# A change to a kernel

A Trainium2 kernel in Tile for eight cores. Each change is traced through the code before it is run; then its result is given, and at the end why.

## The inputs

From the reference program:

~~~python
D_MODEL = 1024
BATCH = 1
SEQ = 2048
DEPTH = 1
CHUNK = 64
Q_BLOCK = 128
N_MIXERS = 3
D_FF = 4 * D_MODEL
EPS = 1e-6
A_HEADS = 8
A_HEAD_DIM = D_MODEL // (2 * A_HEADS)
A_V_DIM = 2 * A_HEAD_DIM
POOL_WINDOWS = (2, 4, 8, 16)
POOL_GROUP = D_MODEL // len(POOL_WINDOWS)
C_HEADS = 8
C_HEAD_DIM = D_MODEL // C_HEADS
C_KV_HEADS = 2
IDX_HEADS = 8
IDX_DIM = 64
TOPK_MAX = 256
C_SPLIT_SIZES = (C_HEADS * C_HEAD_DIM, C_KV_HEADS * C_HEAD_DIM, C_KV_HEADS * C_HEAD_DIM,
                 IDX_HEADS * IDX_DIM, IDX_DIM, IDX_HEADS)
C_IN = sum(C_SPLIT_SIZES)
kernel_name = "hybrid_diffattn_pool_dsa_trunk"
_drawn_inputs = setup_float32
def setup_float32(seed: int = 0) -> dict:
    key = jax.random.key(0)
    ks = jax.random.split(key, 24)
    f32 = jnp.float32
    nA, nB, nC = _n_layers_of(0), _n_layers_of(1), _n_layers_of(2)
    def w(k, shape, fan_in, gain=1.0):
        return jax.random.normal(k, shape, f32) * (gain * fan_in ** -0.5)
    def g(k, shape):
        return 1.0 + 0.02 * jax.random.normal(k, shape, f32)
    def lam(k, shape):
        return 0.1 * jax.random.normal(k, shape, f32)
    return {
        "x": jax.random.normal(ks[0], (BATCH, SEQ, D_MODEL), f32),
        "norm1_g": g(ks[1], (DEPTH, D_MODEL)),
        "norm2_g": g(ks[2], (DEPTH, D_MODEL)),
        "a_w_in": w(ks[3], (nA, D_MODEL, 3 * D_MODEL), D_MODEL),
        "a_q_norm_g": g(ks[4], (nA, A_HEAD_DIM)),
        "a_k_norm_g": g(ks[5], (nA, A_HEAD_DIM)),
        "a_lambda_q1": lam(ks[6], (nA, A_HEAD_DIM)),
        "a_lambda_k1": lam(ks[7], (nA, A_HEAD_DIM)),
        "a_lambda_q2": lam(ks[8], (nA, A_HEAD_DIM)),
        "a_lambda_k2": lam(ks[9], (nA, A_HEAD_DIM)),
        "a_subln_g": g(ks[10], (nA, A_V_DIM)),
        "a_w_out": w(ks[11], (nA, A_HEADS * A_V_DIM, D_MODEL), A_HEADS * A_V_DIM, 0.5),
        "b_w_group": w(ks[12], (nB, len(POOL_WINDOWS), POOL_GROUP, POOL_GROUP), POOL_GROUP),
        "b_scale": g(ks[13], (nB, D_MODEL)),
        "c_w_in": w(ks[14], (nC, D_MODEL, C_IN), D_MODEL),
        "c_q_norm_g": g(ks[15], (nC, C_HEAD_DIM)),
        "c_k_norm_g": g(ks[16], (nC, C_HEAD_DIM)),
        "c_w_out": w(ks[17], (nC, C_HEADS * C_HEAD_DIM, D_MODEL), C_HEADS * C_HEAD_DIM, 0.5),
        "mlp_w1": w(ks[18], (DEPTH, D_MODEL, D_FF), D_MODEL),
        "mlp_w2": w(ks[19], (DEPTH, D_FF, D_MODEL), D_FF, 0.5),
    }
def setup_float32(seed=0):
    import zlib
    import numpy as np
    out = dict(_drawn_inputs(seed))
    spreads = {}
    factors = {'norm1_g': 3.651,
     'norm2_g': 4.854,
     'a_q_norm_g': 7.743,
     'a_k_norm_g': 6.673,
     'a_lambda_q1': 5.427,
     'a_lambda_k2': 8.0,
     'a_subln_g': 6.43}
    for name, (base, spread) in spreads.items():
        noise = np.random.default_rng([zlib.crc32(name.encode()), seed]).standard_normal(out[name].shape)
        drawn = base * np.exp(spread * noise) if base else spread * noise
        out[name] = __import__('jax').numpy.asarray(drawn.astype(out[name].dtype))
    for name, factor in factors.items():
        out[name] = (out[name] * factor).astype(out[name].dtype)
    return out
def setup_inputs():
    return {k: jnp.asarray(v).astype(jnp.bfloat16) for k, v in setup_float32(0).items()}
~~~

## The kernel

This version passes the check below.

~~~python
from contextlib import ExitStack
import concourse.bass as bass
import concourse.tile as tile
from concourse import mybir
from concourse.kernels.custom_comms.mesh import (
    tile_mesh_allgather_device,
    tile_mesh_alltoall_device,
)
from concourse.masks import make_identity
F32 = mybir.dt.float32
BF = mybir.dt.bfloat16
FH = mybir.dt.float16
AF = mybir.ActivationFunctionType
OP = mybir.AluOpType
AX = mybir.AxisListType
GROUPS = [list(range(8))]
EPS = 1e-6
NEG = -1.0e30
OFFLOAD = {}
PBUFS = 24
def input_shard_spec():
    return {}
def kernel(tc, ins, outs):
    nc = tc.nc
    x = ins["x"][0]
    w_in = ins["a_w_in"][0].rearrange("(t p) f -> p t f", p=128)
    w_out = ins["a_w_out"][0].rearrange("(t p) f -> p t f", p=128)
    w1d = ins["mlp_w1"][0].rearrange("(t p) f -> p t f", p=128)
    w2d = ins["mlp_w2"][0].rearrange("(t p) f -> p t f", p=128)
    out = outs[0][0]
    es = ExitStack()
    pid = nc.scalar.partition_id()
    with es, tc.manual_schedule(engines={mybir.EngineType.Pool}):
        cp = es.enter_context(tc.sbuf_pool(name="const", bufs=1))
        wp = es.enter_context(tc.sbuf_pool(name="wts", bufs=1))
        qes = ExitStack()
        qp = qes.enter_context(tc.sbuf_pool(name="qkv", bufs=1))
        nc.scalar.preload_act_table_set("natural_log_exp_and_others")
        xT = qp.tile([128, 8, 2048], BF, name="xT")
        wqt = qp.tile([128, 4, 384], F32, name="raw", bufs=2)
        wq = wqt[:].rearrange("p a b -> p (a b)").bitcast(BF).rearrange("p (t f) -> p t f", f=384)
        ws = qp.tile([128, 8, 384], FH, name="ws")
        g1 = cp.tile([128, 8], BF, name="g1")
        xres = cp.tile([128, 2, 1024], BF, name="xres")
        nc.scalar.dma_start(
            out=xres[:, 0:1, :], in_=x.rearrange("(b q) f -> q b f", b=2)[bass.ds(pid * 128, 128), 0:1, :]
        )
        nc.scalar.dma_start(
            out=xres[:, 1:2, :], in_=x.rearrange("(b q) f -> q b f", b=2)[bass.ds(pid * 128, 128), 1:2, :]
        )
        for j in range(3):
            nc.scalar.dma_start(
                out=wq[:, :, j * 128 : (j + 1) * 128],
                in_=w_in[:, :, bass.ds(pid * 128 + j * 1024, 128)],
            )
        nc.sync.dma_start(out=g1[:], in_=ins["norm1_g"][0].rearrange("(t p) -> p t", p=128))
        mine = cp.tile([128, 2], F32, name="mine")
        allsq = cp.tile([128, 8, 2], F32, name="allsq")
        xsq = qp.tile([128, 2, 1024], BF, name="xsq")
        for p in range(2):
            nc.scalar.activation(
                out=xsq[:, p, :], in_=xres[:, p, :], func=AF.Square, accum_out=mine[:, p : p + 1]
            )
        with tc.collective(replica_groups=GROUPS, shared_outs=[allsq[:]], sems=2) as cc:
            recv_sem, sent_sem = cc.sems
            inc = cc.remote_dma_broadcast_einops(
                allsq[:], mine[:], remote_sem=recv_sem, local_sem=sent_sem, repeat="R p f -> S p R f"
            )
            cc.wait_inc(recv_sem, inc, acquire=[allsq[:]])
            cc.wait_inc(
                sent_sem, nc.gpsimd.remote_dma_broadcast_local_sem_inc, acquire_for_writing=[mine[:]],
                block_collective=True,
            )
        sent = nc.gpsimd.memset(mine[:], 0.0)
        def load_x(a, b):
            d = nc.sync.dma_start_transpose(out=xT[:, :, a:b], in_=x[a:b, :])
            after(sent, d)
            return d
        def after(first, then):
            tc.add_manual_dep(
                then.ins, first.ins.name,
                mybir.DependencyInfo(mybir.DependencyClass.Sync, mybir.DependencyReason.DATA),
                reason="loads in the order of their need",
            )
        load_x(0, 128)
        gq = cp.tile([128, 1], BF, name="gq")
        gk = cp.tile([128, 1], BF, name="gk")
        for half in range(2):
            sl = slice(half * 64, half * 64 + 64)
            nc.gpsimd.dma_start(out=gq[sl, :], in_=ins["a_q_norm_g"].rearrange("o p -> p o"))
            nc.gpsimd.dma_start(out=gk[sl, :], in_=ins["a_k_norm_g"].rearrange("o p -> p o"))
        load_x(128, 256)
        for c in range(1, 8):
            lastx = load_x(c * 256, c * 256 + 256)
        gs = cp.tile([128, 1], BF, name="gs")
        lq = cp.tile([128, 4, 64], BF, name="lq")
        g2 = cp.tile([128, 1024], BF, name="g2")
        nc.gpsimd.dma_start(out=gs[:], in_=ins["a_subln_g"].rearrange("o p -> p o"))
        for j, n in enumerate(("a_lambda_q1", "a_lambda_k1", "a_lambda_q2", "a_lambda_k2")):
            nc.gpsimd.dma_start(out=lq[:, j, :], in_=ins[n][0].partition_broadcast(128))
        def late_loads():
            after(lastx, nc.sync.dma_start(out=g2[:], in_=ins["norm2_g"][0].partition_broadcast(128)))
        ident = cp.tile([128, 128], BF, name="ident")
        make_identity(nc, ident[:])
        identh = cp.tile([128, 128], FH, name="identh")
        nc.vector.tensor_copy(out=identh[:], in_=ident[:])
        ones = cp.tile([128, 1], BF, name="ones")
        nc.vector.memset(ones[:], 1.0)
        maskL = cp.tile([128, 128], BF, name="maskL")
        maskR = cp.tile([128, 128], BF, name="maskR")
        sel = cp.tile([128, 128], BF, name="sel")
        nc.gpsimd.memset(maskL[:], 0.0)
        nc.gpsimd.memset(maskR[:], 0.0)
        nc.gpsimd.memset(sel[:], 0.0)
        for r in (0, 64):
            nc.gpsimd.memset(maskL[r : r + 1, 0:64], 1.0)
            nc.gpsimd.memset(maskR[r : r + 1, 64:128], NEG)
            nc.gpsimd.memset(sel[r : r + 1, :], 1.0)
        epsc = cp.tile([128, 1], F32, name="epsc")
        nc.vector.memset(epsc[:], EPS)
        gqk = cp.tile([128, 1], F32, name="gqk")
        nc.vector.tensor_tensor(out=gqk[:], in0=gq[:], in1=gk[:], op=OP.mult)
        nc.vector.tensor_scalar(out=gqk[:], in0=gqk[:], scalar1=0.125, scalar2=None, op0=OP.mult)
        g1f = cp.tile([128, 8], F32, name="g1f")
        nc.vector.tensor_copy(out=g1f[:], in_=g1[:])
        for t in range(8):
            if t % 8 < 5:
                nc.vector.tensor_scalar(
                    out=ws[:, t, :], in0=wq[:, t, :], scalar1=g1f[:, t : t + 1], scalar2=None, op0=OP.mult
                )
            else:
                nc.scalar.activation(out=ws[:, t, :], in_=wq[:, t, :], func=AF.Copy, scale=g1f[:, t : t + 1])
        gsub = cp.tile([128, 1], F32, name="gsub")
        lprod = cp.tile([128, 2, 64], F32, name="lprod")
        lsum = cp.tile([128, 2], F32, name="lsum")
        lexp = cp.tile([128, 2], F32, name="lexp")
        cvec = cp.tile([128, 2], F32, name="cvec")
        def lambdas():
            nc.vector.tensor_scalar(out=gsub[:], in0=gs[:], scalar1=0.8, scalar2=None, op0=OP.mult)
            lqv = lq[:].rearrange("p (a b) d -> p a b d", b=2)
            nc.vector.tensor_tensor(out=lprod[:], in0=lqv[:, :, 0, :], in1=lqv[:, :, 1, :], op=OP.mult)
            nc.vector.tensor_reduce(out=lsum[:], in_=lprod[:], op=OP.add, axis=AX.X)
            nc.scalar.activation(out=lexp[:], in_=lsum[:], func=AF.Exp)
            nc.vector.memset(cvec[:], 1.0)
            nc.vector.scalar_tensor_tensor(
                out=cvec[:, 1:2], in0=lexp[:, 1:2], scalar=-0.2, in1=lexp[:, 0:1],
                op0=OP.add, op1=OP.subtract,
            )
        aes = ExitStack()
        at = aes.enter_context(tc.sbuf_pool(name="attn1", bufs=1, side="right"))
        psM = es.enter_context(tc.psum_pool(name="psM", bufs=2))
        psS = es.enter_context(tc.psum_pool(name="psS", bufs=2))
        psA = es.enter_context(tc.psum_pool(name="psA", bufs=2))
        qT = at.tile([128, 2048], FH, name="qT")
        kT = at.tile([128, 2048], FH, name="kT")
        vx = at.tile([128, 16, 132], BF, name="vx")
        nc.gpsimd.memset(vx[:, :, 128:129], 1.0)
        raws, ssqs = {}, {}
        rst = cp.tile([128, 4, 16], F32, name="rst")
        def rowstats():
            nc.vector.tensor_scalar(
                out=rst[:, 0, :].rearrange("p (b r) -> p b r", b=2), in0=allsq[:].rearrange("p r b -> p b r"),
                scalar1=1.0 / 1024, scalar2=EPS, op0=OP.mult, op1=OP.add,
            )
            nc.vector.tensor_scalar(out=rst[:, 1, :], in0=rst[:, 0, :], scalar1=EPS, scalar2=None, op0=OP.mult)
            nc.scalar.activation(out=rst[:, 2, :], in_=rst[:, 0, :], func=AF.Ln)
            nc.scalar.activation(out=rst[:, 3, :], in_=rst[:, 2, :], func=AF.Exp, scale=-0.5)
        def project(c):
            raw = raws[c] = qp.tile([128, 4, 384], F32, name="raw", bufs=2)
            ssq = ssqs[c] = qp.tile([128, 4, 4], F32, name="ssq", bufs=2)
            for t in range(4):
                i = c * 4 + t
                ps = psA.tile([128, 512], F32, name="acc")
                for d in range(8):
                    nc.tensor.matmul(
                        ps[:, 0:384], lhsT=xT[:, d, i * 128 : (i + 1) * 128], rhs=ws[:, d, :],
                        start=d == 0, stop=d == 7,
                    )
                nc.scalar.copy(out=raw[:, t, :], in_=ps[:, 0:384])
                sq = qp.tile([128, 256], BF, name="sq", bufs=2)
                nc.scalar.activation(out=sq[:], in_=ps[:, 0:256], func=AF.Square)
                nc.vector.tensor_reduce(
                    out=ssq[:, t, :], in_=sq[:].rearrange("p (a b) -> p a b", b=64), op=OP.add, axis=AX.X
                )
                yield
        def normalize(c):
            raw, ssq = raws[c], ssqs[c]
            st = qp.tile([128, 3, 16], F32, name="st", bufs=2)
            nc.vector.scalar_tensor_tensor(
                out=st[:, 0, :].rearrange("p (a b) -> p a b", b=4), in0=ssq[:], scalar=1.0 / 64,
                in1=rst[:, 1, c * 4 : c * 4 + 4].unsqueeze(2).broadcast_to([128, 4, 4]), op0=OP.mult, op1=OP.add,
            )
            nc.scalar.activation(out=st[:, 1, :], in_=st[:, 0, :], func=AF.Ln)
            nc.scalar.activation(out=st[:, 2, :], in_=st[:, 1, :], func=AF.Exp, scale=-0.5)
            yield
            pq = psA.tile([128, 2, 512], FH, name="acc")
            for t in range(4):
                i = c * 4 + t
                qk = qp.tile([128, 4, 64], FH, name="qk", bufs=2)
                nc.vector.tensor_tensor(
                    out=qk[:], in0=raw[:, t, 0:256].rearrange("p (a b) -> p a b", b=64),
                    in1=st[:, 2, t * 4 : t * 4 + 4].unsqueeze(2).broadcast_to([128, 4, 64]), op=OP.mult,
                )
                qkf = qk[:].rearrange("p a b -> p (a b)")
                nc.tensor.transpose(pq[:, 0, t * 128 : (t + 1) * 128], qkf[:, 0:128], identh[:])
                nc.tensor.transpose(pq[:, 1, t * 128 : (t + 1) * 128], qkf[:, 128:256], identh[:])
            nc.scalar.activation(
                out=qT[:, c * 512 : (c + 1) * 512], in_=pq[:, 0, :], func=AF.Copy, scale=gqk[:]
            )
            nc.scalar.copy(out=kT[:, c * 512 : (c + 1) * 512], in_=pq[:, 1, :])
            for t in range(4):
                nc.gpsimd.tensor_scalar(
                    out=vx[:, c * 4 + t, 0:128], in0=raw[:, t, 256:384], scalar1=rst[:, 3, c * 4 + t : c * 4 + t + 1], scalar2=None,
                    op0=OP.mult,
                )
            yield
        stages = [at.tile([128, 8, 128], BF, name=f"stage{p}") for p in range(2)]
        recv = [cp.tile([128, 8, 128], BF, name=f"recv{p}") for p in range(2)]
        P = {}
        mT = {}
        nqs = [at.tile([128, 4, 128], BF, name=f"nq{b}") for b in range(2)]
        for b in range(2):
            nc.gpsimd.memset(nqs[b][:], 0.0)
        def maxes(g):
            nq = nqs[g % 2]
            for t in range(4):
                i = 4 * g + t
                W = (i + 1) * 128
                nch = (W + 511) // 512
                cm = at.tile([128, 2, 4], F32, name="cm", bufs=2)
                nof = OFFLOAD.get(g, 0)
                if nof:
                    sb = at.tile([128, 2, 2, 512], BF, name="sb", bufs=2)
                for c in range(nch):
                    w = min(512, W - c * 512)
                    ps = [psM.tile([128, 512], F32, name="mx") for m in range(2)]
                    for m in range(2):
                        r = slice(m * 64, m * 64 + 64)
                        nc.tensor.matmul(
                            ps[m][:, 0:w], lhsT=qT[r, i * 128 : (i + 1) * 128], rhs=kT[r, c * 512 : c * 512 + w],
                            start=True, stop=True, skip_group_check=True,
                        )
                    if c == nch - 1:
                        for m in range(2):
                            r = slice(m * 64, m * 64 + 64)
                            nc.tensor.matmul(
                                ps[m][:, w - 128 : w], lhsT=maskL[r, :], rhs=maskR[r, :], start=False, stop=True,
                                skip_group_check=True,
                            )
                    if c < nof:
                        for m in range(2):
                            nc.scalar.copy(out=sb[:, c, m, :], in_=ps[m][:])
                        if c == nof - 1:
                            for k in range(1, nof):
                                nc.vector.tensor_tensor(out=sb[:, 0], in0=sb[:, 0], in1=sb[:, k], op=OP.max)
                            for h in (256, 128):
                                nc.vector.tensor_tensor(
                                    out=sb[:, 0, :, 0:h], in0=sb[:, 0, :, 0:h], in1=sb[:, 0, :, h : 2 * h], op=OP.max
                                )
                    else:
                        for m in range(2):
                            nc.vector.tensor_reduce(
                                out=cm[:, m, c : c + 1], in_=ps[m][:, 0:w], op=OP.max, axis=AX.X
                            )
                    yield
                if nof:
                    nc.vector.tensor_reduce(out=cm[:, :, nof - 1], in_=sb[:, 0, :, 0:128], op=OP.max, axis=AX.X)
                nqv = nq[:, t, :].rearrange("p (a b) -> p a b", b=64)[:, :, 0]
                nc.vector.tensor_reduce(out=nqv, in_=cm[:, :, max(0, nof - 1) : nch], op=OP.max, axis=AX.X, negate=True)
            pm = psA.tile([128, 4, 128], BF, name="acc")
            for t in range(4):
                nc.tensor.transpose(pm[:, t, :], nq[:, t, :], ident[:])
            mT[g] = at.tile([128, 4, 128], BF, name="mT", bufs=2)
            nc.scalar.copy(out=mT[g][:], in_=pm[:])
            yield
        def scores(g):
            mr = mT[g][:].rearrange("p a b -> p (a b)")
            for j in range(4 * g + 4):
                off = max(0, j - 4 * g) * 128
                ps = psS.tile([128, 2, 512], F32, name="s")
                for m in range(2):
                    r = slice(m * 64, m * 64 + 64)
                    nc.tensor.matmul(
                        ps[:, m, off:512], lhsT=kT[r, j * 128 : (j + 1) * 128],
                        rhs=qT[r, g * 512 + off : (g + 1) * 512],
                        start=True, stop=False, skip_group_check=True,
                    )
                for m in range(2):
                    r = slice(m * 64, m * 64 + 64)
                    nc.tensor.matmul(
                        ps[:, m, off:512], lhsT=sel[r, :], rhs=mr[r, off:512],
                        start=False, stop=True, skip_group_check=True,
                    )
                if j >= 4 * g:
                    for m in range(2):
                        r = slice(m * 64, m * 64 + 64)
                        nc.tensor.matmul(
                            ps[:, m, off : off + 128], lhsT=maskR[r, :], rhs=maskL[r, :],
                            start=False, stop=True, skip_group_check=True,
                        )
                pt = at.tile([128, 2, 512], BF, name="P", bufs=PBUFS)
                nc.scalar.activation(out=pt[:, :, off:512], in_=ps[:, :, off:512], func=AF.Exp)
                P[g, j] = pt
                yield
        def values(g):
            o = at.tile([128, 4, 128], F32, name="o", bufs=2)
            for t in range(4):
                i = 4 * g + t
                po = psA.tile([128, 512], F32, name="acc")
                for m in range(2):
                    for j in range(i + 1):
                        nc.tensor.matmul(
                            po[:, m * 132 : m * 132 + 129], lhsT=P[g, j][:, m, t * 128 : (t + 1) * 128],
                            rhs=vx[:, j, 0:129], start=j == 0, stop=j == i,
                        )
                    if m == 0:
                        yield
                pv = po[:, 0:264].rearrange("p (a b) -> p a b", b=132)
                rl = at.tile([128, 2], F32, name="rl", bufs=2)
                nc.vector.reciprocal(out=rl[:], in_=pv[:, :, 128])
                o1 = at.tile([128, 128], F32, name="o1", bufs=2)
                nc.vector.tensor_scalar(
                    out=o1[:], in0=pv[:, 1, 0:128], scalar1=rl[:, 1:2], scalar2=cvec[:, 1:2],
                    op0=OP.mult, op1=OP.mult,
                )
                nc.vector.scalar_tensor_tensor(
                    out=o[:, t, :], in0=pv[:, 0, 0:128], scalar=rl[:, 0:1], in1=o1[:], op0=OP.mult, op1=OP.add
                )
                yield
            osq = at.tile([128, 4, 128], F32, name="osq", bufs=1)
            nc.gpsimd.tensor_tensor(out=osq[:], in0=o[:], in1=o[:], op=OP.mult)
            ost = at.tile([128, 3, 4], F32, name="ost", bufs=2)
            nc.vector.tensor_reduce(out=ost[:, 0, :], in_=osq[:], op=OP.add, axis=AX.X)
            nc.scalar.activation(out=ost[:, 1, :], in_=ost[:, 0, :], func=AF.Ln, scale=1.0 / 128, bias=epsc[:])
            nc.scalar.activation(out=ost[:, 2, :], in_=ost[:, 1, :], func=AF.Exp, scale=-0.5)
            on = at.tile([128, 4, 128], BF, name="on", bufs=2)
            nc.gpsimd.tensor_tensor(
                out=on[:], in0=o[:], in1=ost[:, 2, :].unsqueeze(2).broadcast_to([128, 4, 128]), op=OP.mult
            )
            yield
            pot = psA.tile([128, 4, 128], BF, name="acc")
            for t in range(4):
                nc.tensor.transpose(pot[:, t, :], on[:, t, :], ident[:])
            t0 = g % 2 * 4
            nc.vector.tensor_scalar(
                out=stages[g // 2][:, t0 : t0 + 4, :], in0=pot[:], scalar1=gsub[:], scalar2=None, op0=OP.mult
            )
        wo = wp.tile([128, 8, 1024], BF, name="wo")
        w1 = [wp.tile([128, 8, 2048], BF, name="w1a"), None]
        chain = []
        late_loads()
        def load(out, in_):
            d = nc.sync.dma_start(out=out, in_=in_)
            after(chain[-2] if len(chain) >= 2 else lastx, d)
            chain.append(d)
        for j in range(4):
            load(wo[:, j * 2 : j * 2 + 2, :], w_out[:, j * 2 : j * 2 + 2, :])
        for j in range(8):
            load(w1[0][:, j, :], w1d[:, j, 0:2048])
        def a2a(p):
            tile_mesh_alltoall_device(tc, recv[p][:], stages[p][:], replica_groups=GROUPS)
        def seq(*parts):
            for q in parts:
                if callable(q):
                    q()
                else:
                    yield from q
        def together(*lanes):
            lanes = [[g, n, 0] for g, n in lanes]
            while lanes:
                lane = min(lanes, key=lambda q: q[2] / q[1])
                lane[2] += 1
                if next(lane[0], StopIteration) is StopIteration:
                    lanes.remove(lane)
        rowstats()
        together((project(0), 4))
        together((project(1), 4), (normalize(0), 2))
        together((seq(normalize(1), project(2)), 6), (maxes(0), 5))
        together((seq(normalize(2), project(3)), 6), (maxes(1), 9), (scores(0), 4))
        together((maxes(2), 13), (scores(1), 8), (seq(normalize(3), lambdas, values(0)), 12))
        qes.close()
        wp2 = es.enter_context(tc.sbuf_pool(name="wts2", bufs=1, reuse_waits="tile"))
        w1[1] = wp2.tile([128, 8, 2048], BF, name="w1b")
        for j in range(8):
            load(w1[1][:, j, :], w1d[:, j, 2048:4096])
        uT = [wp2.tile([128, 8, 128], BF, name=f"uT{p}") for p in range(2)]
        hs = [wp2.tile([128, 1024], F32, name=f"hs{p}") for p in range(2)]
        def outproj(p):
            h = hs[p]
            for c in range(2):
                py = psA.tile([128, 512], F32, name="acc")
                for t in range(8):
                    nc.tensor.matmul(
                        py[:], lhsT=recv[p][:, t, :], rhs=wo[:, t, c * 512 : (c + 1) * 512],
                        start=t == 0, stop=t == 7,
                    )
                nc.vector.tensor_tensor(
                    out=h[:, c * 512 : (c + 1) * 512], in0=py[:], in1=xres[:, p, c * 512 : (c + 1) * 512], op=OP.add
                )
            u = wp2.tile([128, 1024], BF, name="u", bufs=2)
            hst = wp2.tile([128, 4], F32, name="hst", bufs=2)
            nc.scalar.activation(out=u[:], in_=h[:], func=AF.Square, accum_out=hst[:, 0:1])
            nc.scalar.activation(out=hst[:, 1:2], in_=hst[:, 0:1], func=AF.Ln, scale=1.0 / 1024, bias=epsc[:])
            nc.scalar.activation(out=hst[:, 2:3], in_=hst[:, 1:2], func=AF.Exp, scale=-0.5)
            nc.vector.scalar_tensor_tensor(
                out=u[:], in0=h[:], scalar=hst[:, 2:3], in1=g2[:], op0=OP.mult, op1=OP.mult
            )
            return u
        def transpose_u(p, u):
            pu = psA.tile([128, 8, 128], BF, name="acc")
            for t in range(8):
                nc.tensor.transpose(pu[:, t, :], u[:, t * 128 : (t + 1) * 128], ident[:])
            nc.vector.tensor_copy(out=uT[p][:], in_=pu[:])
        def mlp1(p):
            hT = (wp2 if p == 0 else mp).tile([128, 32, 128], BF, name=f"hT{p}")
            for f in range(4):
                ph = psS.tile([128, 2, 512], F32, name="s")
                phv = ph[:].rearrange("p a (b c) -> p (a b) c", c=128)
                for j in range(8):
                    ff = f * 8 + j
                    for t in range(8):
                        nc.tensor.matmul(
                            phv[:, j, :], lhsT=w1[ff // 16][:, t, ff % 16 * 128 : (ff % 16 + 1) * 128],
                            rhs=uT[p][:, t, :], start=t == 0, stop=t == 7,
                        )
                rl2 = wp2.tile([128, 8, 128], BF, name="rl2", bufs=2)
                nc.scalar.activation(out=rl2[:], in_=phv, func=AF.Relu)
                nc.vector.tensor_tensor(out=hT[:, f * 8 : f * 8 + 8, :], in0=rl2[:], in1=rl2[:], op=OP.mult)
            return hT
        def mlp2(p, hT):
            for c in range(2):
                py = psA.tile([128, 512], F32, name="acc")
                for ff in range(32):
                    nc.tensor.matmul(
                        py[:], lhsT=hT[:, ff, :], rhs=w2[ff // 16][:, ff % 16, c * 512 : (c + 1) * 512],
                        start=ff == 0, stop=ff == 31,
                    )
                ot = mp.tile([128, 512], BF, name="ot", bufs=2)
                nc.vector.tensor_tensor(out=ot[:], in0=py[:], in1=hs[p][:, c * 512 : (c + 1) * 512], op=OP.add)
                every = mp.tile([128, 8, 512], BF, name="every", bufs=1)
                tile_mesh_allgather_device(
                    tc, every[:], ot[:], "R p f -> S p R f", replica_groups=GROUPS
                )
                nc.sync.dma_start(
                    out=out[p * 1024 : (p + 1) * 1024, c * 512 : (c + 1) * 512].rearrange(
                        "(r p) f -> p r f", p=128
                    ),
                    in_=every[:],
                )
        together((maxes(3), 17), (scores(2), 12), (seq(values(1), lambda: a2a(0)), 10))
        together((scores(3), 16), (values(2), 10))
        u0 = outproj(0)
        together((values(3), 10))
        transpose_u(0, u0)
        a2a(1)
        hT0 = mlp1(0)
        aes.close()
        mp = es.enter_context(tc.sbuf_pool(name="mlp", bufs=1, side="right", reuse_waits="tile"))
        w2 = [mp.tile([128, 16, 1024], BF, name=f"w2{k}") for k in range(2)]
        for j in range(16):
            load(w2[j // 8][:, j % 8 * 2 : j % 8 * 2 + 2, :], w2d[:, j * 2 : j * 2 + 2, :])
        transpose_u(1, outproj(1))
        hT1 = mlp1(1)
        mlp2(0, hT0)
        mlp2(1, hT1)
~~~

## The check

Each version is built for the chip and then run in the instruction-level simulator with its race detector on. The run must end, and the outputs must be finite and agree with the reference within bounds. A version can fail by a data race, a semaphore race, a deadlock, NaN or inf, wrong values, a read of memory that it has not written, or a refusal by the build. The simulator fills memory that was never written with NaN and refuses most reads of bytes that still belong to an earlier tile. Tile gives a tile its slot at its first write; tiles of one tag take their slots in the order in which the code first writes them, while other ready work may be reordered; a deadlock over slots is found when the kernel is built.

## Change 1, to the kernel above

~~~diff
--- before.py
+++ after.py
@@ -30,7 +30,7 @@
     out = outs[0][0]
     es = ExitStack()
     pid = nc.scalar.partition_id()
-    with es, tc.manual_schedule(engines={mybir.EngineType.Pool}):
+    with es, tc.manual_schedule(engines={mybir.EngineType.Pool, mybir.EngineType.PE}):
         cp = es.enter_context(tc.sbuf_pool(name="const", bufs=1))
         wp = es.enter_context(tc.sbuf_pool(name="wts", bufs=1))
         qes = ExitStack()
@@ -176,6 +176,8 @@
                         ps[:, 0:384], lhsT=xT[:, d, i * 128 : (i + 1) * 128], rhs=ws[:, d, :],
                         start=d == 0, stop=d == 7,
                     )
+                    if d in (1, 3, 5):
+                        yield
                 nc.scalar.copy(out=raw[:, t, :], in_=ps[:, 0:384])
                 sq = qp.tile([128, 256], BF, name="sq", bufs=2)
                 nc.scalar.activation(out=sq[:], in_=ps[:, 0:256], func=AF.Square)
@@ -304,6 +306,7 @@
                 yield
         def values(g):
             o = at.tile([128, 4, 128], F32, name="o", bufs=2)
+            ost = at.tile([128, 3, 4], F32, name="ost", bufs=2)
             for t in range(4):
                 i = 4 * g + t
                 po = psA.tile([128, 512], F32, name="acc")
@@ -326,15 +329,20 @@
                 nc.vector.scalar_tensor_tensor(
                     out=o[:, t, :], in0=pv[:, 0, 0:128], scalar=rl[:, 0:1], in1=o1[:], op0=OP.mult, op1=OP.add
                 )
+                if g == 3:
+                    nc.vector.scalar_tensor_tensor(
+                        out=o1[:], in0=o[:, t, :], scalar=1.0, in1=o[:, t, :], op0=OP.mult, op1=OP.mult,
+                        accum_out=ost[:, 0, t : t + 1],
+                    )
                 yield
-            osq = at.tile([128, 4, 128], F32, name="osq", bufs=1)
-            nc.gpsimd.tensor_tensor(out=osq[:], in0=o[:], in1=o[:], op=OP.mult)
-            ost = at.tile([128, 3, 4], F32, name="ost", bufs=2)
-            nc.vector.tensor_reduce(out=ost[:, 0, :], in_=osq[:], op=OP.add, axis=AX.X)
+            if g < 3:
+                osq = at.tile([128, 4, 128], F32, name="osq", bufs=1)
+                nc.gpsimd.tensor_tensor(out=osq[:], in0=o[:], in1=o[:], op=OP.mult)
+                nc.vector.tensor_reduce(out=ost[:, 0, :], in_=osq[:], op=OP.add, axis=AX.X)
             nc.scalar.activation(out=ost[:, 1, :], in_=ost[:, 0, :], func=AF.Ln, scale=1.0 / 128, bias=epsc[:])
             nc.scalar.activation(out=ost[:, 2, :], in_=ost[:, 1, :], func=AF.Exp, scale=-0.5)
             on = at.tile([128, 4, 128], BF, name="on", bufs=2)
-            nc.gpsimd.tensor_tensor(
+            (nc.gpsimd if g < 3 else nc.vector).tensor_tensor(
                 out=on[:], in0=o[:], in1=ost[:, 2, :].unsqueeze(2).broadcast_to([128, 4, 128]), op=OP.mult
             )
             yield
@@ -365,6 +373,11 @@
                     q()
                 else:
                     yield from q
+        def some(gen, n):
+            for _ in range(n):
+                if next(gen, StopIteration) is StopIteration:
+                    return
+                yield
         def together(*lanes):
             lanes = [[g, n, 0] for g, n in lanes]
             while lanes:
@@ -373,11 +386,12 @@
                 if next(lane[0], StopIteration) is StopIteration:
                     lanes.remove(lane)
         rowstats()
-        together((project(0), 4))
-        together((project(1), 4), (normalize(0), 2))
-        together((seq(normalize(1), project(2)), 6), (maxes(0), 5))
-        together((seq(normalize(2), project(3)), 6), (maxes(1), 9), (scores(0), 4))
-        together((maxes(2), 13), (scores(1), 8), (seq(normalize(3), lambdas, values(0)), 12))
+        together((project(0), 16))
+        together((project(1), 16), (normalize(0), 2))
+        p2 = project(2)
+        together((seq(normalize(1), some(p2, 7)), 9), (maxes(0), 5))
+        together((seq(p2, normalize(2)), 11), (maxes(1), 9), (scores(0), 4))
+        together((maxes(2), 13), (scores(1), 8), (seq(project(3), normalize(3), lambdas), 18), (values(0), 10))
         qes.close()
         wp2 = es.enter_context(tc.sbuf_pool(name="wts2", bufs=1, reuse_waits="tile"))
         w1[1] = wp2.tile([128, 8, 2048], BF, name="w1b")
~~~

### Trace

1. Hunks in order.
 - `manual_schedule` gains `mybir.EngineType.PE`: TensorE now issues in the order the code writes its instructions.
 - `project` yields after d = 1, 3 and 5, so a `psA` tile (tag `acc`, bufs=2) stays open across yields. Its yields go from 4 to 16.
 - `values`: `ost` is created earlier. For g == 3 a VectorE `scalar_tensor_tensor` with `accum_out` fills `ost[:, 0, t]`, using `o1` as scratch. `osq` and its reduce run only for g < 3. `on` for g == 3 moves to VectorE.
 - `some(gen, n)` is new.
 - The `together` calls are rewritten: `project(2)` is split over two calls, `project(3)` moves to the last one, and `values(0)` leaves the `seq` that held `normalize(3)` and `lambdas` to become a lane of its own.

2. Lane counts. `project` makes 4 × (3 + 1) = 16 yields and `normalize` 2. `values` makes 4 × 2 + 1 = 9 yields plus a final segment. `maxes(0)`: 4 + 1 = 5. `maxes(1)`: W = 640, 768, 896, 1024, two chunks each, 8 + 1 = 9. `maxes(2)`: W = 1152 to 1536, three chunks each, 12 + 1 = 13. `some(p2, 7)` gives 7, so 2 + 7 = 9; the remainder 16 − 7 = 9 plus 2 is 11. All match the constants in the diff.

3. Can fixed TensorE order meet a third `acc` tile while two are half written? In the second call `project(1)` holds at most one and `pq` is the other; `pq` is written and emptied inside one segment. In the third call, the `pm` segment of `maxes(0)` is picked at 4/5 = 0.8, where the other lane has at least 8/9, so `p2` has run 6 or 7 segments and holds one tile (t = 1). `pm` takes the second slot. `p2` then crosses into the fourth call with t = 1 open, where `maxes(1)` adds a single `pm`. Two slots suffice in each case.

4. The last call has two lanes that hold `acc` across yields: `project(3)` and `values(0)` (at `if m == 0: yield`). `pm` of `maxes(2)` is picked at 12/13 = 0.923. By then the project lane has k/18 ≥ 0.923, so k ≥ 17 and all 16 project segments are done. `values(0)` at 9/10 = 0.9 is lower, so its tenth segment has been run. No tile is open. `pot`, picked at 0.9, comes after project segment 17 as well (16/18 = 0.889 is lower). `pq` follows at 17/18. Slot deadlock is closed by these ratios.

5. Are the moved projections still ahead of their readers? `maxes(2)` reads `qT` and `kT` up to column 1536, which `normalize(2)` wrote in the fourth call; `scores(1)` reads them up to 1024. `maxes(1)` reads up to 1024, written by `normalize(1)` in the third. `values(0)` reads `vx[:, 0:4]`, from `normalize(0)`, and `P[0, j]` from `scores(0)` in the fourth call. `normalize(3)` precedes `maxes(3)`. These orders hold.

6. Next, the names that `values(0)` reads besides those. `cvec` is created with `cvec = cp.tile([128, 2], F32, name="cvec")`, and only `lambdas` writes it: `nc.vector.memset(cvec[:], 1.0)` and then `out=cvec[:, 1:2]`. `gsub` likewise is written only by `nc.vector.tensor_scalar(out=gsub[:], in0=gs[:], ...)` in `lambdas`. The old line was `(seq(normalize(3), lambdas, values(0)), 12)`: the generator of `values(0)` produced nothing until `lambdas` had been called. Does the new call keep that order?

7. Run it. Lanes are maxes/13, scores/8, project-normalize-lambdas/18, values/10, all at 0. First pass: one segment each; the values lane emits t = 0, m = 0 (one matmul, j = 0) and yields. Ratios become 0.077, 0.125, 0.056, 0.1. Project runs again (0.111), maxes runs (0.154), and then values at 0.1 is the minimum. Its second segment emits t = 0, m = 1, `rl`, and then `scalar1=rl[:, 1:2], scalar2=cvec[:, 1:2]`. The project lane has made 2 of its 16 segments by then.

8. `lambdas` is called only when `seq` moves past `normalize(3)`, which is the lane's 19th `next` (16 + 2 yields first). So the read of `cvec[:, 1:2]` is written far ahead of its memset. All four t of `values(0)` read it: the eighth segment, t = 3, is picked at 0.7. Its tenth segment, which reads `scalar1=gsub[:]`, is picked at 0.9, also before the 19th project-lane step.

9. Could the scheduler put `lambdas` first? Only TensorE and Pool are in written order, so VectorE may reorder ready work. Dependencies, however, are tracked from the access history in written order: the read sees no earlier writer, and the later memset becomes a write after a read, held behind it. Reordering therefore cannot rescue the read. `cvec` has no slot at that point either, since a slot comes with the first write. The access is to bytes never written under that name.

10. Remaining places. The g == 3 code: `accum_out=ost[:, 0, t : t + 1]` covers all four columns before the Ln reads them; operands are F32 in SBUF, and `o1` has been consumed before it is overwritten. `P` slots in `(scores(3), 16), (values(2), 10)`: 12 old tiles plus 16 new exceed 24, so the thirteenth needs a `P[2, j]` freed. Its segment is picked at 12/16 = 0.75, after the eighth values segment at 0.7, the last reader. `scores(2)` needs 8 + 12 = 20 after `values(0)`. Neither blocks TensorE.

11. Weighing. Slot and ordering risks from written TensorE order close by count. The certain fault is the read of `cvec` in the second segment of `values(0)`, with `gsub` the same later; no schedule avoids it. NaN values would only follow from that read. The forecast is a failure by reading memory that was never written.

Verdict before the run: it reads memory that it has not written, or goes out of bounds (chance of passing: 3 in 100).

### Result

The version read memory that it had not written, or went out of bounds.

~~~text
concourse.bass_interp.WorkerFailure: Worker process crashed during simulation: 1 (exit code 1), 2 (exit code 1), 3 (exit code 1), 4 (exit code 1), 5 (exit code 1), 6 (exit code 1), 7 (exit code 1), 8 (exit code 1)
Worker 1 raised RuntimeError: Attempt to read data for sbuf tensor cvec_194 (id: 32) accessed memory that's uninitialized
(The other workers' errors are in this exception's `raised`, and on stderr.)
~~~

## Trying a fix

Steps 6 to 8 found this fault. The uninitialized `cvec_194` is the tile `cvec`, whose column `cvec[:, 1:2]` `values(0)` reads before `lambdas` writes it. A repair must write `lambdas` ahead of every segment of `values(0)`, covering `gsub` too, while keeping the separate lanes.

~~~diff
--- before.py
+++ after.py
@@ -392,5 +392,6 @@
         together((seq(normalize(1), some(p2, 7)), 9), (maxes(0), 5))
         together((seq(p2, normalize(2)), 11), (maxes(1), 9), (scores(0), 4))
-        together((maxes(2), 13), (scores(1), 8), (seq(project(3), normalize(3), lambdas), 18), (values(0), 10))
+        lambdas()
+        together((maxes(2), 13), (scores(1), 8), (seq(project(3), normalize(3)), 18), (values(0), 10))
         qes.close()
         wp2 = es.enter_context(tc.sbuf_pool(name="wts2", bufs=1, reuse_waits="tile"))
~~~

`lambdas` needs only `gs` and `lq`, loaded far above, so its early call gives `cvec` and `gsub` their writes before any reader. It never yielded, so all lane counts, the TensorE order and the `acc` slots stay as traced; no space is added. The remaining risk is a fault hidden behind the first: the sum that `accum_out` leaves for g == 3, or a wait between the TensorE and Pool orders. The slot counts speak for a pass. Chance of passing: 89 in 100.

The patched version passed the check.

The pass confirms that writing `lambdas()` before the last `together` cures the reads of `cvec` and `gsub`; the patched version was not run on a chip. It gives up only the place of `lambdas` in the project lane. "ahead of every segment of `values(0)`" asks for more than is needed: the first segment reads neither tile, so ahead of the second is enough. The g == 3 path and the TensorE order were not tested alone.

## Why change 1 failed

The change made `values(0)` a lane of its own, so its reads of `cvec` and `gsub` are written before `lambdas` is called. Dependencies follow written order, so a read written first gets no edge from a later write. Before the change, `seq(normalize(3), lambdas, values(0))` protected the reader, since `values(0)` emitted nothing until `lambdas` had been called. The message names only `cvec`; the same fault in `gsub` is read from the code. A chip would be harmed too: the code leaves group 0 scaled by whatever bytes lie in the two tiles (not run).

The trace in hindsight. The forecast of the failure was right, and steps 6 to 8 decided it.

Step 9's "`cvec` has no slot at that point either" rested on the slot rule alone; the build finished and the simulator reached the read, so it stays unconfirmed.

The patched version keeps the PE order, the split `project` and the g == 3 path, and it passed: the build met no slot deadlock and the simulator no further fault there.

To carry over. When a generator is taken out of a sequential chain and made a parallel lane, list every name it reads, find each writer, and compute from the lane ratios whether the writer's segment is emitted first.
